# A change to a kernel

A Trainium2 kernel in Tile for eight cores. Each change is traced through the code before it is run; then its result is given, and at the end why.

## The inputs

From the reference program:

~~~python
D_MODEL = 1024
BATCH = 1
SEQ = 1024
DEPTH = 1
HEAD_DIM = 64
A_GROUPS = 12
A_WIDTH = A_GROUPS * HEAD_DIM
A_CHUNK = 128
B_BLOCKS = 12
B_WIDTH = 768
B_BLOCK_DIM = B_WIDTH // B_BLOCKS
B_CONV = 4
RG_C = 8.0
C_HEADS = 12
C_WIDTH = C_HEADS * HEAD_DIM
C_CONFIGS = ((128, 1), (512, 4), (2048, 16))
ATT_BLOCK = 128
N_BUCKETS = 32
MAX_DISTANCE = 2048
N_BRANCH = 3
D_FF = 2816
FFN_CONV = 3
EPS = 1e-6
NEG_INF = -1e30
IN_COLS = 2 * A_WIDTH + 2 * B_WIDTH + 3 * C_WIDTH + N_BRANCH * D_MODEL
kernel_name = "hybrid_gated_parallel_mixers"
_first_inputs = setup_float32
~~~

The reference program's inputs, by name, type and shape, before any split over the cores:

~~~text
x: bfloat16 [1, 1024, 1024]
c: bfloat16 [1, 1024]
w_ada: bfloat16 [1, 1024, 6144]
b_ada: bfloat16 [1, 6144]
norm1: bfloat16 [1, 1024]
w_in: bfloat16 [1, 1024, 8448]
a_ln: bfloat16 [1, 768]
a_ws: bfloat16 [1, 12, 128, 128]
a_bs: bfloat16 [1, 12, 128]
b_conv_w: bfloat16 [1, 4, 768]
b_conv_b: bfloat16 [1, 768]
b_wa: bfloat16 [1, 12, 64, 64]
b_ba: bfloat16 [1, 768]
b_wx: bfloat16 [1, 12, 64, 64]
b_bx: bfloat16 [1, 768]
b_lam: bfloat16 [1, 768]
rel_table: bfloat16 [32, 12]
p_a: bfloat16 [1, 768, 1024]
p_b: bfloat16 [1, 768, 1024]
p_c: bfloat16 [1, 768, 1024]
w_out: bfloat16 [1, 1024, 1024]
norm2: bfloat16 [1, 1024]
f_wgate: bfloat16 [1, 1024, 2816]
f_wup: bfloat16 [1, 1024, 2816]
f_conv_w: bfloat16 [1, 3, 2816]
f_conv_b: bfloat16 [1, 2816]
f_wdown: bfloat16 [1, 2816, 1024]
final_norm: bfloat16 [1024]
~~~

## The kernel

This version passes the check below. Parts that the changes do not touch are left out, as marked.

~~~python
import math
import numpy as np
import ml_dtypes
import concourse.bass as bass
from concourse import mybir
BF = mybir.dt.bfloat16
F32 = mybir.dt.float32
AF = mybir.ActivationFunctionType
OP = mybir.AluOpType
C8 = ("core_a", "core_b", "hbm")
GROUPS = [list(range(8))]
EPS = 1e-6
U_LEN = 1152
def input_shard_spec():
    return {
        "x": (None, C8, None),
        "f_wgate": (None, None, C8),
        "f_wup": (None, None, C8),
        "f_conv_w": (None, None, C8),
        "f_conv_b": (None, C8),
    }
def _bucket(dist):
    max_exact = 16
    d = np.maximum(dist, 1).astype(np.float32)
    large = max_exact + (np.log(d / max_exact) / np.log(2048 / max_exact) * 16).astype(np.int32)
    large = np.minimum(large, 31)
    return np.where(dist < max_exact, dist, large).astype(np.int32)
def _consts():
    bf = ml_dtypes.bfloat16
    y = np.arange(U_LEN)
# ... lines 31 to 42 left out
    ident = np.eye(128, dtype=np.float32)
    tri = np.triu(np.ones((128, 128), np.float32))
    ind = np.zeros((128, 768), np.float32)
    for g in range(12):
        ind[g, g * 64:(g + 1) * 64] = 1.0
    ones = np.ones((128, 128), np.float32)
    main = np.concatenate([ident, tri, ones, ident[::-1]], axis=1).astype(bf)
    side = np.concatenate([oh, ind], axis=1)[:36].astype(bf)
    return main, side
def kernel(tc, ins, outs):
    nc = tc.nc
    main_c, side_c = _consts()
    main_d = nc.inline_tensor(main_c, name="main_tab")
    side_d = nc.inline_tensor(side_c, name="side_tab")
    u_d = nc.dram_tensor("u_scratch", [2, U_LEN], F32)
    g2_d = nc.dram_tensor("g2_scratch", [1024], F32)
    x = ins["x"]
    out = outs[0]
    w_in = ins["w_in"][0].rearrange("(k p) n -> p k n", p=128)
    w_ada = ins["w_ada"][0].rearrange("(p j) n -> p j n", j=8)
    g = nc.gpsimd
    sy = nc.sync
    def after(dma, on):
        tc.add_manual_dep(dma.ins, on.ins.name, mybir.DependencyInfo(mybir.DependencyClass.Sync, mybir.DependencyReason.DATA), reason="hold back")
        return dma
    def bcast(dst, src, name, **pat):
        with tc.collective(replica_groups=GROUPS, shared_outs=[dst], sems=1, stream=name) as cc:
            (recv,) = cc.sems
            n = cc.remote_dma_broadcast_einops(dst, src, remote_sem=recv, **pat)
            cc.wait_inc(recv, n, acquire=[dst])
            return cc.last_trigger
    def a2a(dst, src, name):
        pat = "R p S f -> S p R f" if len(dst.shape) == 3 else "R p S b f -> S p R b f"
        return bcast(dst, src, name, rearrange=pat)
    def ag(dst, src, name):
        pat = "R p f -> S p R f" if len(dst.shape) == 3 else "R p b f -> S p R b f"
        return bcast(dst, src, name, repeat=pat)
    with tc.sbuf_pool(name="pers", bufs=1) as pers, \
# ... lines 81 to 84 left out
        def mm_tile(shape=(128, 512), dt=F32):
            return psm.tile(list(shape), dt, name="mm", tag="mm")
        def big_tile(shape, dt=F32):
            return pss.tile(list(shape), dt, name="sps", tag="s")
        tcount = [0]
        def t_tile(shape, dt=F32, i=None):
            if i is None:
                tcount[0] += 1
                i = tcount[0] % 2
            return pst.tile(list(shape), dt, name="tps", tag=f"t{i}")
        xo = pers.tile([128, 1024], BF, name="xo")
        sy.dma_start(xo[:], x[0, :, :])
        con = pers.tile([128, 512], BF, name="con")
        sy.dma_start(con[:], main_d[:, :])
        cT = pers.tile([128, 8], BF, name="cT")
        nc.scalar.dma_start(cT[:], ins["c"][:, :].rearrange("o (p j) -> p (o j)", j=8))
        ident, tri, ones, flip = (con[:, i * 128:(i + 1) * 128] for i in range(4))
        vra = pers.tile([32, 128], BF, name="vra")
        vr = pers.tile([32, 128], BF, name="vr")
        nc.vector.memset(vra[:], 0.0)
        nc.vector.memset(vr[:], 0.0)
        nc.scalar.dma_start(vra[0:8, :], ins["norm1"][0].rearrange("(k p) -> k p", p=128))
        pidS = nc.sync.partition_id()
        hpS = pidS % 6
        bs = pers.tile([12, 128], BF, name="bs")
        vr2 = pers.tile([4, 384], BF, name="vr2")
        nc.vector.memset(vr2[:], 0.0)
        ind = pers.tile([12, 768], BF, name="ind")
        g.dma_start(vr2[0:3, 0:352], ins["f_conv_w"][0])
        g.dma_start(vr2[3:4, 0:352], ins["f_conv_b"][:, :])
        g.dma_start(vr[8:16, :], ins["norm2"][0].rearrange("(k p) -> k p", p=128))
        mhalf = pers.tile([128, 8], F32, name="mhalf")
        nc.vector.memset(mhalf[:], -0.5)
        epsc = pers.tile([128, 1], F32, name="epsc")
        nc.vector.memset(epsc[:], EPS)
        vca = pers.tile([128, 32], F32, name="vca")
        vc = pers.tile([128, 32], F32, name="vc")
        vf = pers.tile([128, 3, 4], F32, name="vf")
        adaL = pers.tile([128, 6], F32, name="adaL")
        ada1 = pers.tile([128, 8, 2], F32, name="ada1")
        ada2 = pers.tile([128, 8, 4], F32, name="ada2")
        adaf = ada2[:].rearrange("p r i -> p (r i)")
        G1, SH2, SC2, G2 = (adaf[:, 8 * i:8 * i + 8] for i in range(4))
        SH1, SC1 = (ada1[:].rearrange("p r i -> p (r i)")[:, 8 * i:8 * i + 8] for i in range(2))
        s1 = pers.tile([128, 8], F32, name="s1")
        s2 = pers.tile([128, 8], F32, name="s2")
        g1h = pers.tile([128, 8], F32, name="g1h")
        sp4 = pers.tile([128, 2], F32, name="sp4")
        hb = pers.tile([128, 2], F32, name="hb")
        xTo = pers.tile([128, 8, 128], F32, name="xTo")
        identf = pers.tile([128, 128], F32, name="identf")
        wsT = pers.tile([128, 12, 128], BF, name="wsT")
        BB = pers.tile([128, 2, 1024], F32, name="BB", tag="BB")
        relx = pers.tile([36, 2], BF, name="relx")
        wab = pers.tile([128, 2, 128], BF, name="wab")
        aln = pers.tile([128, 768], BF, name="aln")
        fnb = pers.tile([128, 1024], BF, name="fnb")
        qz = pers.tile([128, 2, 1024], BF, name="qz", tag="QZ")
        wp = pers.tile([128, 3, 6, 1024], BF, name="wp", tag="A")
        wo = pers.tile([128, 8, 1024], BF, name="wo", tag="WO")
        wg = pers.tile([128, 8, 352], BF, name="wg")
        wu = pers.tile([128, 8, 352], BF, name="wu")
        bdst = pers.tile([128, 8, 128], BF, name="bdst")
        cdst = pers.tile([128, 8, 128], BF, name="cdst")
        tr = pers.tile([128, 2, 1024], F32, name="tr", tag="TM")
        vln = pers.tile([128, 768], BF, name="vln")
        oa = pers.tile([128, 768], BF, name="oa")
        oT = pers.tile([128, 2, 6, 128], BF, name="oT")
        st6 = pers.tile([128, 2, 6], F32, name="st6")
        mv = pers.tile([128, 2], F32, name="mv")
        ra = pers.tile([128, 1], F32, name="ra")
        x0 = pers.tile([128, 1], F32, name="x0")
# ... lines 157 to 160 left out
        with tc.sbuf_pool(name="ph1", bufs=1) as ph1:
            xnT = ph1.tile([128, 8, 1024], BF, name="xnT")
            wB = [ph1.tile([128, 8, 128], BF, name=f"wB{j}", tag=f"wB{j}") for j in range(4)]
            wT = ph1.tile([128, 8, 320], BF, name="wT")
            wG = ph1.tile([128, 8, 384], BF, name="wG")
            wsn = ph1.tile([128, 12, 128], BF, name="wsn")
            cond = ph1.tile([128, 8], BF, name="cond")
            with tc.sbuf_pool(name="ph0", bufs=1) as ph0:
                wada = ph0.tile([128, 8, 256], BF, name="wada")
                sy.dma_start(wada[:], w_ada[:, :, bass.ds(pidS * 256, 256)])
                xA = [ph0.tile([128, 8, 4, 128], BF, name=f"xA{i}") for i in range(2)]
                def load_b(j):
                    return sy.dma_start(wB[j][:], w_in[:, :, bass.ds(hpS * 128 + 1536 + 768 * j, 128)])
                sy.dma_start(vra[8:10, :], ins["b_ada"][:, bass.ds(pidS * 256, 256)].rearrange("o (s c) -> (o s) c", c=128))
# ... lines 175 to 185 left out
                junk = ph0.tile([128, 1024], BF, name="junk")
                ssq = ph0.tile([128, 4], F32, name="ssq")
# ... lines 188 to 192 left out
                th = ph0.tile([128, 8], F32, name="th")
                nc.vector.tensor_scalar(th[:], cT[:], -80.0, None, op0=OP.max)
                nc.scalar.activation(th[:], th[:], AF.Exp, scale=-1.0)
                xs = ph0.tile([128, 1024], BF, name="xs")
# ... lines 197 to 200 left out
                xT = ph0.tile([128, 8, 128], BF, name="xT")
# ... lines 202 to 228 left out
                side = pers.tile([36, U_LEN], BF, name="side", tag="AD")
# ... lines 230 to 235 left out
                after(sy.dma_start(wT[:, :, 192:320], w_in[:, :, bass.ds(hpS * 128 + 4608, 128)]), last)
                def wpart(b, hf):
                    nm = ("p_a", "p_b", "p_c")[b]
                    return lambda: sy.dma_start(wp[:, b, 3 * hf:3 * hf + 3], ins[nm][0].rearrange("(k p) n -> p k n", p=128)[:, 3 * hf:3 * hf + 3])
                def wopart(hf):
                    return lambda: sy.dma_start(wo[:, 4 * hf:4 * hf + 4], ins["w_out"][0].rearrange("(k p) n -> p k n", p=128)[:, 4 * hf:4 * hf + 4])
                wada2 = []
                def load_ada2():
                    for j in range(4):
                        wada2.append(ph1.tile([128, 2, 512], BF, name=f"wadb{j}", tag=f"wB{j}"))
                        d = sy.dma_start(wada2[j][:], w_ada[:, 2 * j:2 * j + 2, bass.ds(pidS * 512 + 2048, 512)])
                    return d
                after(sy.dma_start(wG[:], w_in[:, :, bass.ds(pidS * 384 + 5376, 384)]), last)
                after(sy.dma_start(wsn[:], ins["a_ws"][0].rearrange("g t s -> t g s")), last)
                after(sy.dma_start(bs[:], ins["a_bs"][0]), last)
                after(sy.dma_start(ind[:], side_d[0:12, U_LEN:]), last)
                loads = [
                    lambda: sy.dma_start(aln[:], ins["a_ln"][0:1, :].broadcast_to([128, 768])),
                ] + [wpart(0, 0), wpart(0, 1), load_ada2] + [wpart(b, hf) for b in (1, 2) for hf in range(2)] + [wopart(0), wopart(1)] + [
                    lambda: sy.dma_start(wg[:], ins["f_wgate"][0].rearrange("(k p) n -> p k n", p=128)),
                    lambda: sy.dma_start(wu[:], ins["f_wup"][0].rearrange("(k p) n -> p k n", p=128)),
                    lambda: sy.dma_start(fnb[:], ins["final_norm"][:].unsqueeze(0).broadcast_to([128, 1024])),
                ]
                def more(inst, n=1):
                    for _ in range(n):
                        if loads:
                            after(loads.pop(0)(), inst)
                def modulate(k):
                    src = xA[k // 4][:, :, k % 4, :]
                    dst = xnT[:, k, :].rearrange("p (r t) -> p r t", t=128)
                    if k % 4 == 2:
                        nc.scalar.activation(dst, src, AF.Identity, bias=SH1[:, k:k + 1], scale=s1[:, k:k + 1])
                    else:
                        nc.vector.tensor_scalar(dst, src, s1[:, k:k + 1], SH1[:, k:k + 1], op0=OP.mult, op1=OP.add)
                us = pers.tile([2, U_LEN], F32, name="us", tag="GD")
                mx = ph1
                def proj(w, n):
                    ps = mm_tile()
                    for k in range(8):
                        nc.tensor.matmul(ps[:], lhsT=w[:, k, :], rhs=xnT[:, k, n * 512:(n + 1) * 512], start=k == 0, stop=k == 7)
                    return ps
                xp = mx.tile([128, 3 + 1024], BF, name="xp")
                nc.vector.memset(xp[:, 0:3], 0.0)
                bps = [mm_tile() for n in range(2)]
                for hf in range(2):
                    for k in range(4 * hf, 4 * hf + 4):
                        modulate(k)
                    for n in range(2):
                        for k in range(4 * hf, 4 * hf + 4):
                            nc.tensor.matmul(bps[n][:], lhsT=wB[0][:, k, :], rhs=xnT[:, k, n * 512:(n + 1) * 512], start=k == 0, stop=k == 7)
                vps = t_tile((128, 32), BF)
                nc.tensor.transpose(vps[:], vr[:], ident[0:32, 0:32])
                nc.vector.tensor_copy(vc[:], vps[:])
                ps = t_tile((128, 12), BF)
                for t in range(3):
                    nc.tensor.transpose(ps[:, 4 * t:4 * t + 4], vr2[:, t * 128:(t + 1) * 128], ident[0:4, 0:4])
                nc.vector.tensor_copy(vf[:].rearrange("p t j -> p (t j)"), ps[:])
                nc.vector.tensor_copy(identf[:], ident)
                for n in range(2):
                    nc.scalar.activation(xp[:, 3 + n * 512:3 + (n + 1) * 512], bps[n][:], AF.Copy)
                lm = ph0.tile([128, 4], F32, name="lm")
                nc.vector.tensor_scalar(lm[:, 0:1], vc[:, 29:30], -1.0, 0.0, op0=OP.mult, op1=OP.max)
                nc.vector.scalar_tensor_tensor(lm[:, 1:2], lm[:, 0:1], 2.0, vc[:, 29:30], op0=OP.mult, op1=OP.add)
                nc.scalar.activation(lm[:, 2:3], lm[:, 1:2], AF.Exp, scale=-1.0)
                nc.scalar.activation(lm[:, 3:4], lm[:, 2:3], AF.Ln, bias=1.0)
                nc.vector.tensor_tensor(lm[:, 0:1], lm[:, 0:1], lm[:, 3:4], op=OP.add)
                nc.vector.tensor_scalar(sp4[:, 0:1], lm[:, 0:1], 4.0, None, op0=OP.mult)
                nc.vector.tensor_scalar(sp4[:, 1:2], lm[:, 0:1], -4.0, None, op0=OP.mult)
                nc.vector.tensor_scalar(hb[:], vc[:, 27:29], 0.5, None, op0=OP.mult)
                nc.scalar.preload_act_table_set("exp_and_others")
            with tc.sbuf_pool(name="mix", bufs=1, reuse_waits="tile") as mx:
                xb = mx.tile([128, 1024], BF, name="xb")
                c1 = mx.tile([128, 1024], F32, name="c1")
                av = mx.tile([128, 1024], F32, name="av")
                c2, xi = tr[:, 0, :], tr[:, 1, :]
                kT = mx.tile([128, 1024], BF, name="kT")
                gb = mx.tile([128, 1024], BF, name="gb")
                asrc = mx.tile([128, 8, 192], BF, name="asrc")
                vv = mx.tile([128, 8, 2, 65], BF, name="vv")
                bsrc = mx.tile([128, 8, 128], BF, name="bsrc")
                csrc = mx.tile([128, 8, 128], BF, name="csrc")
                gsrc = mx.tile([128, 8, 3, 128], BF, name="gsrc")
# ... lines 318 to 352 left out
                for h in range(2):
                    g.dma_start(BB[:, h, :], bass.AP(u_d, h * U_LEN, [[1, 128], [1, 1024]]))
                def gate(b, n, chunk):
                    ps = mm_tile()
                    for k in range(8):
                        nc.tensor.matmul(ps[:], lhsT=wG[:, k, b * 128:(b + 1) * 128], rhs=xnT[:, k, n * 512:(n + 1) * 512], start=k == 0, stop=k == 7)
                        if chunk and k % 2 == 1 and k < 7:
                            yield .53
                    more(nc.scalar.activation(gsrc[:, 4 * n:4 * n + 4, b, :], ps[:].rearrange("p (s t) -> p s t", t=128), AF.Tanh, scale=0.5))
                    yield .53
                nc.scalar.activation(c1[:], c1[:], AF.Sqrt)
                nc.scalar.preload_act_table_set("gelu_apprx_tanh_and_others")
                adst = pers.tile([128, 8, 192], BF, name="adst", tag="AD")
                gdst = pers.tile([128, 8, 3, 128], BF, name="gdst", tag="GD")
# ... lines 367 to 378 left out
                SP_, PB, PT, ST, OPS = {}, {}, {}, {}, {}
                at = tc.sbuf_pool(name="att", bufs=2)
                with at as at:
                    def S(qb):
                        w = (qb + 1) * 128
                        for h in range(2):
                            sps = SP_[h] = big_tile((128, 1024))
                            for n in range(0, w, 512):
                                e = min(n + 512, w)
                                nc.tensor.matmul(sps[:, n:e], lhsT=qz[:, h, qb * 128:(qb + 1) * 128], rhs=kT[:, n:e], start=True, stop=True)
                    SBT = {}
                    def TT(qb, h):
                        w = (qb + 1) * 128
                        if h == 0:
                            ST[qb] = at.tile([128, 4], F32, name="st")
                        sb = SBT[h] = at.tile([128, 1024], F32, name="sb")
                        nc.vector.tensor_tensor_reduce(sb[:, 0:w], SP_[h][:, 0:w], BB[:, h, 896 - qb * 128:1024], 1.0, 3e38, OP.add, OP.min, ST[qb][:, h:h + 1])
                    def E(qb, h):
                        w = (qb + 1) * 128
                        pb = PB[h] = at.tile([128, 1024], BF, name=f"pb{h}", bufs=1)
                        return nc.scalar.activation(pb[:, 0:w], SBT[h][:, 0:w], AF.Exp, bias=ST[qb][:, h:h + 1], scale=-1.0)
                    def T(qb, h):
                        w = (qb + 1) * 128
                        tps = t_tile((128, 1024), BF, h)
                        for kb in range(qb + 1):
                            nc.tensor.transpose(tps[:, kb * 128:(kb + 1) * 128], PB[h][:, kb * 128:(kb + 1) * 128], ident)
                        pt = PT[h] = at.tile([128, 1024], BF, name=f"pt{h}", bufs=1)
                        if h == 0:
                            nc.scalar.activation(pt[:, 0:w], tps[:, 0:w], AF.Copy)
                        else:
                            nc.vector.tensor_copy(pt[:, 0:w], tps[:, 0:w])
                    def PV(qb):
                        ops = t_tile((128, 2, 65), F32, 0)
                        for h in range(2):
                            for kb in range(qb + 1):
                                nc.tensor.matmul(ops[:, h, :], lhsT=PT[h][:, kb * 128:(kb + 1) * 128], rhs=vv[:, kb, h, :], start=kb == 0, stop=kb == qb)
                        nc.vector.reciprocal(ST[qb][:, 2:4], ops[:, :, 64])
                        nc.vector.tensor_tensor(csrc[:, qb, :].rearrange("p (h e) -> p h e", h=2), ops[:, :, 0:64],
                                                ST[qb][:, 2:4].unsqueeze(2).broadcast_to([128, 2, 64]), op=OP.mult)
                    tm2 = []
                    def filler():
# ... lines 420 to 432 left out
                        for q in range(2):
# ... lines 434 to 436 left out
                            nc.vector.tensor_tensor(wsT[:, q * 6:q * 6 + 6, :], ps[:].rearrange("p (g t) -> p g t", t=128),
                                                    tri.unsqueeze(1).broadcast_to([128, 6, 128]), op=OP.mult)
                            yield .4
                        aps2 = mm_tile((128, 8))
                        for s in range(4):
                            for j in range(8):
                                nc.tensor.matmul(aps2[:, s:s + 1], lhsT=wada2[j // 2][:, j % 2, s * 128:(s + 1) * 128], rhs=cond[:, j:j + 1], start=j == 0, stop=j == 7)
                        nc.vector.tensor_tensor(adaL[:, 2:6], aps2[:, 0:4], vc[:, 18:22], op=OP.add)
                        ag(ada2[:], adaL[:, 2:6], "ada2")
                        g.dma_start(g2_d[:].rearrange("(k p) -> p k", p=128), G2)
                        yield .8
                        for i in range(2):
                            ps = mm_tile((128, 384))
                            nc.tensor.matmul(ps[:], lhsT=bs[:], rhs=ind[:, i * 384:(i + 1) * 384], start=True, stop=False)
                            for gg in range(6):
                                gi = i * 6 + gg
                                nc.tensor.matmul(ps[:, gg * 64:(gg + 1) * 64], lhsT=wsT[:, gi, :], rhs=vln[:, gi * 64:(gi + 1) * 64], start=False, stop=gg == 5)
                            nc.vector.tensor_tensor(oa[:, i * 384:(i + 1) * 384].rearrange("p (r c) -> p r c", c=96), ps[:].rearrange("p (r c) -> p r c", c=96), adst[:, 4 * i:4 * i + 4, 0:96], op=OP.mult)
                            yield .5
                        to_channels(0, lambda j: oa[:, j * 128:(j + 1) * 128], ident)
                        yield .5
                        mgt = pers.tile([128, 2, 8, 128], F32, name="mgt", tag="TM")
                        tm2.append(mgt)
                        for b in range(2):
                            src = oT[:, 0] if b == 0 else bdst[:]
                            for c in range(4):
# ... lines 463 to 470 left out
                                yield .8
                    def to_channels(i, src, perm):
                        ps = mm_tile((128, 768), BF)
                        for j in range(6):
                            nc.tensor.transpose(ps[:, j * 128:(j + 1) * 128], src(j), perm)
                        nc.vector.tensor_copy(oT[:, i].rearrange("p k t -> p (k t)"), ps[:])
                        return oT[:, i]
                    fl = filler()
                    def fill(us):
                        while us > 0:
                            c = next(fl, None)
                            if c is None:
                                return
                            us -= c
                    order = [7, 6, 5, 4, 0, 3, 1, 2]
                    for t in range(8):
# ... lines 487 to 491 left out
                        for k in range(8):
                            nc.tensor.matmul(ps[:], lhsT=xnT[:, k, t * 128:(t + 1) * 128], rhs=wT[:, k, :], start=k == 0, stop=k == 7)
                        i_ = nc.scalar.activation(asrc[:, t, :], ps[:, 0:192], AF.Gelu_apprx_tanh)
                        nc.scalar.activation(vv[:, t, :, 0:64], ps[:, 192:320].rearrange("p (h e) -> p h e", h=2), AF.Copy)
                        if t in (0, 3, 6):
                            more(i_)
                    nc.scalar.preload_act_table_set("exp_and_others")
                    a2a(adst[:], asrc[:], "A")
                    fill(1.0)
                    E(7, 0)
                    E(7, 1)
                    quota = [2.4, 2.2, 2.2, 2.0, 2.0, 2.0, 2.0, 2.0]
                    for i, qb in enumerate(order):
                        nx = order[i + 1] if i < 7 else None
                        if nx is not None:
                            S(nx)
                            TT(nx, 0)
                            TT(nx, 1)
                        fill(quota[i] * .5)
                        T(qb, 0)
                        T(qb, 1)
                        if nx is not None:
                            E(nx, 0)
                        fill(quota[i] * .25)
                        if nx is not None:
                            E(nx, 1)
                        fill(quota[i] * .25)
                        PV(qb)
                    a2a(cdst[:], csrc[:], "C")
                    fill(99)
                    mgt = tm2[0]
                    while loads:
                        more(last)
        with tc.sbuf_pool(name="ph2", bufs=1, reuse_waits="tile") as p2:
            mg = mgt[:, 0]
            tm = mgt[:, 1]
            mgb = p2.tile([128, 8, 128], BF, name="mgb")
            nc.vector.tensor_scalar(g1h[:], G1, 0.5, None, op0=OP.mult)
            nc.vector.scalar_tensor_tensor(s2[:], SC2, 1.0, vc[:, 8:16], op0=OP.add, op1=OP.mult)
            src = to_channels(1, lambda j: cdst[:, j, :], flip)
            def ctile(c):
                return (mm_tile if c % 2 == 0 else t_tile)((128, 2, 128))
            for c in range(4):
                ps = ctile(c)
                sl = slice(2 * c, 2 * c + 2)
                for m in range(2):
                    for k in range(6):
                        nc.tensor.matmul(ps[:, m, :], lhsT=wp[:, 2, k, (2 * c + m) * 128:(2 * c + m + 1) * 128], rhs=src[:, k, :], start=k == 0, stop=k == 5)
                nc.vector.scalar_tensor_tensor(tm[:, sl, :], gflat[:, 16 + 2 * c:18 + 2 * c, :], 1.0, ps[:], op0=OP.add, op1=OP.mult)
                nc.vector.tensor_tensor(mgb[:, sl, :], mg[:, sl, :], tm[:, sl, :], op=OP.add)
            x1s = pers.tile([128, 2, 1024], F32, name="x1s", tag="BB")
            x1T = x1s[:, 0].rearrange("p (k t) -> p k t", t=128)
            sq = p2.tile([128, 8, 128], BF, name="sq")
            warm = p2.tile([128, 2], F32, name="warm")
            nc.scalar.activation(warm[:, 0:1], g1h[:, 0:1], AF.Abs)
            nc.scalar.activation(warm[:, 1:2], warm[:, 0:1], AF.Sqrt)
            for c in range(4):
                ps = ctile(c)
                for m in range(2):
                    mm = 2 * c + m
                    for k in range(8):
                        nc.tensor.matmul(ps[:, m, :], lhsT=wo[:, k, mm * 128:(mm + 1) * 128], rhs=mgb[:, k, :], start=k == 0, stop=k == 7)
                for m in range(2):
                    mm = 2 * c + m
                    nc.vector.scalar_tensor_tensor(x1T[:, mm, :], ps[:, m, :], g1h[:, mm:mm + 1], xTo[:, mm, :], op0=OP.mult, op1=OP.add)
                nc.scalar.activation(sq[:, 2 * c:2 * c + 2, :], x1T[:, 2 * c:2 * c + 2, :], AF.Square)
            ps = mm_tile((128, 128))
            for k in range(8):
                nc.tensor.matmul(ps[:], lhsT=ones, rhs=sq[:, k, :], start=k == 0, stop=k == 7)
            r2 = p2.tile([128, 128], F32, name="r2")
            nc.scalar.activation(r2[:], ps[:], AF.Sqrt, bias=epsc[:], scale=1.0 / 1024)
            nc.vector.reciprocal(r2[:], r2[:])
            nc.scalar.activation(warm[:, 0:1], warm[:, 1:2], AF.Gelu_apprx_tanh)
            xn2s = p2.tile([128, 8, 128], BF, name="xn2s")
            xn2 = [pers.tile([128, 8, 4, 128], BF, name="xn2a", tag="WO"), p2.tile([128, 8, 4, 128], BF, name="xn2b")]
            g2b = pers.tile([128, 1024], F32, name="g2b", tag="QZ")
            g.dma_start(g2b[:], g2_d[:].unsqueeze(0).broadcast_to([128, 1024]))
            x1 = x1s[:, 1]
            for hf in range(2):
                ps = t_tile((128, 512))
                for m in range(4):
                    nc.tensor.transpose(ps[:, m * 128:(m + 1) * 128], x1T[:, hf * 4 + m, :], identf[:])
                nc.scalar.activation(x1[:, hf * 512:(hf + 1) * 512], ps[:], AF.Copy)
            for hf in range(2):
                sl = slice(4 * hf, 4 * hf + 4)
                nc.vector.tensor_tensor(tm[:, sl, :], x1T[:, sl, :], r2[:].unsqueeze(1).broadcast_to([128, 4, 128]), op=OP.mult)
                for k in range(4 * hf, 4 * hf + 4):
                    if k % 2 == 0:
                        nc.scalar.activation(xn2s[:, k, :], tm[:, k, :], AF.Identity, bias=SH2[:, k:k + 1], scale=s2[:, k:k + 1])
                    else:
                        nc.vector.tensor_scalar(xn2s[:, k, :], tm[:, k, :], s2[:, k:k + 1], SH2[:, k:k + 1], op0=OP.mult, op1=OP.add)
                trx = ag(xn2[hf][:], xn2s[:, sl, :], f"Y{hf}")
            wd = p2.tile([128, 3, 8, 1024], BF, name="wd")
            wdr = ins["f_wdown"][0].rearrange("(r c) n -> c r n", r=8)
            for t, pw in enumerate((128, 128, 96)):
                for q in range(2):
                    after(sy.dma_start(wd[0:pw, t, 4 * q:4 * q + 4], wdr[t * 128:t * 128 + pw, 4 * q:4 * q + 4]), trx)
            with tc.sbuf_pool(name="ffn", bufs=2) as fp:
                hdst = []
                for t, pw in enumerate((128, 128, 96)):
                    gp = fp.tile([128, 2 + 1024], BF, name="gp")
                    hs = p2.tile([128, 8, 128], BF, name=f"hs{t}")
                    hd = p2.tile([128, 8, 128], BF, name=f"hd{t}")
                    hdst.append(hd)
                    if pw < 128:
                        nc.gpsimd.memset(hs[96:128], 0.0)
                    nc.vector.memset(gp[:, 0:2], 0.0)
                    for n in range(2):
                        sl = slice(n * 512, (n + 1) * 512)
                        pgu = [mm_tile(), big_tile((128, 512))]
                        for wi, wt in enumerate((wg, wu)):
                            for k in range(8):
                                nc.tensor.matmul(pgu[wi][0:pw, :], lhsT=wt[:, k, t * 128:t * 128 + pw], rhs=xn2[k // 4][:, 4 * n:4 * n + 4, k % 4, :], start=k == 0, stop=k == 7)
                            if wi == 0:
                                nc.scalar.activation(gp[0:pw, 2 + n * 512:2 + (n + 1) * 512], pgu[0][0:pw, :], AF.Copy)
                        cv = fp.tile([128, 512], F32, name="cv")
                        ge = fp.tile([128, 512], BF, name="ge")
                        nc.vector.tensor_scalar(cv[0:pw, :], gp[0:pw, 2 + n * 512:514 + n * 512], vf[0:pw, t, 2:3], None, op0=OP.mult)
                        nc.vector.scalar_tensor_tensor(cv[0:pw, :], gp[0:pw, 1 + n * 512:513 + n * 512], vf[0:pw, t, 1:2], cv[0:pw, :], op0=OP.mult, op1=OP.add)
                        nc.vector.scalar_tensor_tensor(cv[0:pw, :], gp[0:pw, n * 512:512 + n * 512], vf[0:pw, t, 0:1], cv[0:pw, :], op0=OP.mult, op1=OP.add)
                        nc.scalar.activation(ge[0:pw, :], cv[0:pw, :], AF.Gelu_apprx_tanh, bias=vf[0:pw, t, 3:4])
                        nc.vector.tensor_tensor(hs[0:pw, 4 * n:4 * n + 4, :].rearrange("p s t -> p (s t)"), ge[0:pw, :], pgu[1][0:pw, :], op=OP.mult)
                    a2a(hd[:], hs[:], f"H{t}")
                yps = [t_tile((128, 512), F32, n) for n in range(2)]
                for t, pw in enumerate((128, 128, 96)):
                    for n in range(2):
                        for r in range(8):
                            nc.tensor.matmul(yps[n][:], lhsT=hdst[t][0:pw, r, :], rhs=wd[0:pw, t, r, n * 512:(n + 1) * 512], start=t == 0 and r == 0, stop=t == 2 and r == 7)
                x2 = tm[:].rearrange("p k t -> p (k t)")
                sqj = mg[:, 0:4, :].rearrange("p k t -> p (k t)")
                sf = p2.tile([128, 4], F32, name="sf")
                for n in range(2):
                    sl = slice(n * 512, (n + 1) * 512)
                    nc.vector.tensor_tensor(x2[:, sl], yps[n][:], g2b[:, sl], op=OP.mult)
                    nc.vector.tensor_tensor(x2[:, sl], x2[:, sl], x1[:, sl], op=OP.add)
                    nc.scalar.activation(sqj, x2[:, sl], AF.Square, accum_out=sf[:, n:n + 1])
                nc.vector.tensor_scalar(sf[:, 2:3], sf[:, 0:1], sf[:, 1:2], 1.0 / 1024, op0=OP.add, op1=OP.mult)
                nc.vector.tensor_scalar(sf[:, 2:3], sf[:, 2:3], EPS, None, op0=OP.add)
                g.tensor_tensor(sf[:, 3:4], sf[:, 2:3], mhalf[:, 0:1], op=OP.pow)
                yo = p2.tile([128, 1024], BF, name="yo")
                fin = pers.tile([128, 8, 1024], BF, name="fin", tag="A")
                for n in range(2):
                    sl = slice(n * 512, (n + 1) * 512)
                    nc.vector.scalar_tensor_tensor(yo[:, sl], x2[:, sl], sf[:, 3:4], fnb[:, sl], op0=OP.mult, op1=OP.mult)
                ag(fin[:], yo[:], "F")
                sy.dma_start(out=out[0].rearrange("(r p) d -> p r d", p=128), in_=fin[:])
~~~

## The check

Each version is built for the chip and then run in the instruction-level simulator with its race detector on. The run must end, and the outputs must be finite and agree with the reference within bounds. A version can fail by a data race, a semaphore race, a deadlock, NaN or inf, wrong values, a read of memory that it has not written, or a refusal by the build. The simulator fills memory that was never written with NaN and refuses most reads of bytes that still belong to an earlier tile. Tile gives a tile its slot at its first write; tiles of one tag take their slots in the order in which the code first writes them, while other ready work may be reordered; a deadlock over slots is found when the kernel is built.

## Change 1, to the kernel above

~~~diff
--- before.py
+++ after.py
@@ -55,7 +55,6 @@
     main_d = nc.inline_tensor(main_c, name="main_tab")
     side_d = nc.inline_tensor(side_c, name="side_tab")
     u_d = nc.dram_tensor("u_scratch", [2, U_LEN], F32)
-    g2_d = nc.dram_tensor("g2_scratch", [1024], F32)
     x = ins["x"]
     out = outs[0]
     w_in = ins["w_in"][0].rearrange("(k p) n -> p k n", p=128)
@@ -112,6 +111,7 @@
         ind = pers.tile([12, 768], BF, name="ind")
         g.dma_start(vr2[0:3, 0:352], ins["f_conv_w"][0])
         g.dma_start(vr2[3:4, 0:352], ins["f_conv_b"][:, :])
+        g.dma_start(vr[0:8, :], ins["final_norm"][:].rearrange("(k p) -> k p", p=128))
         g.dma_start(vr[8:16, :], ins["norm2"][0].rearrange("(k p) -> k p", p=128))
         mhalf = pers.tile([128, 8], F32, name="mhalf")
         nc.vector.memset(mhalf[:], -0.5)
@@ -132,13 +132,11 @@
         sp4 = pers.tile([128, 2], F32, name="sp4")
         hb = pers.tile([128, 2], F32, name="hb")
         xTo = pers.tile([128, 8, 128], F32, name="xTo")
-        identf = pers.tile([128, 128], F32, name="identf")
         wsT = pers.tile([128, 12, 128], BF, name="wsT")
         BB = pers.tile([128, 2, 1024], F32, name="BB", tag="BB")
         relx = pers.tile([36, 2], BF, name="relx")
         wab = pers.tile([128, 2, 128], BF, name="wab")
         aln = pers.tile([128, 768], BF, name="aln")
-        fnb = pers.tile([128, 1024], BF, name="fnb")
         qz = pers.tile([128, 2, 1024], BF, name="qz", tag="QZ")
         wp = pers.tile([128, 3, 6, 1024], BF, name="wp", tag="A")
         wo = pers.tile([128, 8, 1024], BF, name="wo", tag="WO")
@@ -254,7 +252,6 @@
                 ] + [wpart(0, 0), wpart(0, 1), load_ada2] + [wpart(b, hf) for b in (1, 2) for hf in range(2)] + [wopart(0), wopart(1)] + [
                     lambda: sy.dma_start(wg[:], ins["f_wgate"][0].rearrange("(k p) n -> p k n", p=128)),
                     lambda: sy.dma_start(wu[:], ins["f_wup"][0].rearrange("(k p) n -> p k n", p=128)),
-                    lambda: sy.dma_start(fnb[:], ins["final_norm"][:].unsqueeze(0).broadcast_to([128, 1024])),
                 ]
                 def more(inst, n=1):
                     for _ in range(n):
@@ -290,7 +287,6 @@
                 for t in range(3):
                     nc.tensor.transpose(ps[:, 4 * t:4 * t + 4], vr2[:, t * 128:(t + 1) * 128], ident[0:4, 0:4])
                 nc.vector.tensor_copy(vf[:].rearrange("p t j -> p (t j)"), ps[:])
-                nc.vector.tensor_copy(identf[:], ident)
                 for n in range(2):
                     nc.scalar.activation(xp[:, 3 + n * 512:3 + (n + 1) * 512], bps[n][:], AF.Copy)
                 lm = ph0.tile([128, 4], F32, name="lm")
@@ -443,7 +439,6 @@
                                 nc.tensor.matmul(aps2[:, s:s + 1], lhsT=wada2[j // 2][:, j % 2, s * 128:(s + 1) * 128], rhs=cond[:, j:j + 1], start=j == 0, stop=j == 7)
                         nc.vector.tensor_tensor(adaL[:, 2:6], aps2[:, 0:4], vc[:, 18:22], op=OP.add)
                         ag(ada2[:], adaL[:, 2:6], "ada2")
-                        g.dma_start(g2_d[:].rearrange("(k p) -> p k", p=128), G2)
                         yield .8
                         for i in range(2):
                             ps = mm_tile((128, 384))
@@ -500,7 +495,7 @@
                     fill(1.0)
                     E(7, 0)
                     E(7, 1)
-                    quota = [2.4, 2.2, 2.2, 2.0, 2.0, 2.0, 2.0, 2.0]
+                    quota = [1.8, 1.6, 1.6, 1.4, 1.4, 1.3, 1.3, 1.3]
                     for i, qb in enumerate(order):
                         nx = order[i + 1] if i < 7 else None
                         if nx is not None:
@@ -520,6 +515,26 @@
                     a2a(cdst[:], csrc[:], "C")
                     fill(99)
                     mgt = tm2[0]
+                    sh2 = pers.tile([128, 8, 2], BF, name="sh2")
+                    sh2f = pers.tile([128, 8], F32, name="sh2f")
+                    bgu = pers.tile([128, 3, 2], F32, name="bgu")
+                    gbias = pers.tile([128, 3], F32, name="gbias")
+                    wsum = pers.tile([128, 3], F32, name="wsum")
+                    nc.vector.tensor_copy(sh2[:, :, 0], SH2)
+                    nc.vector.tensor_tensor(sh2f[:], SH2, sh2[:, :, 0], op=OP.subtract)
+                    nc.vector.tensor_copy(sh2[:, :, 1], sh2f[:])
+                    bps = big_tile((128, 3, 2, 2))
+                    nc.vector.memset(bps[:], 0.0)
+                    for t, pw in enumerate((128, 128, 96)):
+                        for wi, wt in enumerate((wg, wu)):
+                            for k in range(8):
+                                nc.tensor.matmul(bps[0:pw, t, wi, :], lhsT=wt[:, k, t * 128:t * 128 + pw], rhs=sh2[:, k, :], start=k == 0, stop=k == 7)
+                    nc.vector.tensor_copy(bgu[:], bps[:, :, :, 0])
+                    nc.vector.tensor_tensor(bgu[:], bgu[:], bps[:, :, :, 1], op=OP.add)
+                    nc.vector.tensor_tensor(wsum[:], vf[:, :, 0], vf[:, :, 1], op=OP.add)
+                    nc.vector.tensor_tensor(wsum[:], wsum[:], vf[:, :, 2], op=OP.add)
+                    nc.vector.tensor_tensor(wsum[:], wsum[:], bgu[:, :, 0], op=OP.mult)
+                    nc.vector.tensor_tensor(gbias[:], wsum[:], vf[:, :, 3], op=OP.add)
                     while loads:
                         more(last)
         with tc.sbuf_pool(name="ph2", bufs=1, reuse_waits="tile") as p2:
@@ -539,12 +554,12 @@
                         nc.tensor.matmul(ps[:, m, :], lhsT=wp[:, 2, k, (2 * c + m) * 128:(2 * c + m + 1) * 128], rhs=src[:, k, :], start=k == 0, stop=k == 5)
                 nc.vector.scalar_tensor_tensor(tm[:, sl, :], gflat[:, 16 + 2 * c:18 + 2 * c, :], 1.0, ps[:], op0=OP.add, op1=OP.mult)
                 nc.vector.tensor_tensor(mgb[:, sl, :], mg[:, sl, :], tm[:, sl, :], op=OP.add)
-            x1s = pers.tile([128, 2, 1024], F32, name="x1s", tag="BB")
-            x1T = x1s[:, 0].rearrange("p (k t) -> p k t", t=128)
+            x1T = pers.tile([128, 8, 128], F32, name="x1T", tag="BB")
+            xn2 = pers.tile([128, 4, 8, 256], BF, name="xn2", tag="A")
+            r2b = p2.tile([128, 8, 128], F32, name="r2b")
             sq = p2.tile([128, 8, 128], BF, name="sq")
-            warm = p2.tile([128, 2], F32, name="warm")
-            nc.scalar.activation(warm[:, 0:1], g1h[:, 0:1], AF.Abs)
-            nc.scalar.activation(warm[:, 1:2], warm[:, 0:1], AF.Sqrt)
+            ys = p2.tile([128, 8, 128], BF, name="ys")
+            nc.scalar.preload_act_table_set("natural_log_exp_and_others")
             for c in range(4):
                 ps = ctile(c)
                 for m in range(2):
@@ -554,33 +569,20 @@
                 for m in range(2):
                     mm = 2 * c + m
                     nc.vector.scalar_tensor_tensor(x1T[:, mm, :], ps[:, m, :], g1h[:, mm:mm + 1], xTo[:, mm, :], op0=OP.mult, op1=OP.add)
+                    if m == 0:
+                        nc.scalar.activation(ys[:, mm, :], x1T[:, mm, :], AF.Copy, scale=s2[:, mm:mm + 1])
+                    else:
+                        nc.vector.tensor_scalar(ys[:, mm, :], x1T[:, mm, :], s2[:, mm:mm + 1], None, op0=OP.mult)
+                ag(xn2[:, c], ys[:, 2 * c:2 * c + 2, :].rearrange("p k t -> p (k t)"), f"Y{c}")
                 nc.scalar.activation(sq[:, 2 * c:2 * c + 2, :], x1T[:, 2 * c:2 * c + 2, :], AF.Square)
             ps = mm_tile((128, 128))
             for k in range(8):
                 nc.tensor.matmul(ps[:], lhsT=ones, rhs=sq[:, k, :], start=k == 0, stop=k == 7)
             r2 = p2.tile([128, 128], F32, name="r2")
-            nc.scalar.activation(r2[:], ps[:], AF.Sqrt, bias=epsc[:], scale=1.0 / 1024)
-            nc.vector.reciprocal(r2[:], r2[:])
-            nc.scalar.activation(warm[:, 0:1], warm[:, 1:2], AF.Gelu_apprx_tanh)
-            xn2s = p2.tile([128, 8, 128], BF, name="xn2s")
-            xn2 = [pers.tile([128, 8, 4, 128], BF, name="xn2a", tag="WO"), p2.tile([128, 8, 4, 128], BF, name="xn2b")]
-            g2b = pers.tile([128, 1024], F32, name="g2b", tag="QZ")
-            g.dma_start(g2b[:], g2_d[:].unsqueeze(0).broadcast_to([128, 1024]))
-            x1 = x1s[:, 1]
-            for hf in range(2):
-                ps = t_tile((128, 512))
-                for m in range(4):
-                    nc.tensor.transpose(ps[:, m * 128:(m + 1) * 128], x1T[:, hf * 4 + m, :], identf[:])
-                nc.scalar.activation(x1[:, hf * 512:(hf + 1) * 512], ps[:], AF.Copy)
-            for hf in range(2):
-                sl = slice(4 * hf, 4 * hf + 4)
-                nc.vector.tensor_tensor(tm[:, sl, :], x1T[:, sl, :], r2[:].unsqueeze(1).broadcast_to([128, 4, 128]), op=OP.mult)
-                for k in range(4 * hf, 4 * hf + 4):
-                    if k % 2 == 0:
-                        nc.scalar.activation(xn2s[:, k, :], tm[:, k, :], AF.Identity, bias=SH2[:, k:k + 1], scale=s2[:, k:k + 1])
-                    else:
-                        nc.vector.tensor_scalar(xn2s[:, k, :], tm[:, k, :], s2[:, k:k + 1], SH2[:, k:k + 1], op0=OP.mult, op1=OP.add)
-                trx = ag(xn2[hf][:], xn2s[:, sl, :], f"Y{hf}")
+            nc.scalar.activation(r2[:], ps[:], AF.Ln, bias=epsc[:], scale=1.0 / 1024)
+            nc.scalar.activation(r2[:], r2[:], AF.Exp, scale=-0.5)
+            trx = ag(r2b[:], r2[:], "r2")
+            nc.scalar.preload_act_table_set("gelu_apprx_tanh_and_others")
             wd = p2.tile([128, 3, 8, 1024], BF, name="wd")
             wdr = ins["f_wdown"][0].rearrange("(r c) n -> c r n", r=8)
             for t, pw in enumerate((128, 128, 96)):
@@ -595,43 +597,64 @@
                     hdst.append(hd)
                     if pw < 128:
                         nc.gpsimd.memset(hs[96:128], 0.0)
-                    nc.vector.memset(gp[:, 0:2], 0.0)
+                    nc.vector.tensor_scalar(gp[:, 0:2], bgu[:, t, 0:1].broadcast_to([128, 2]), -1.0, None, op0=OP.mult)
                     for n in range(2):
                         sl = slice(n * 512, (n + 1) * 512)
                         pgu = [mm_tile(), big_tile((128, 512))]
                         for wi, wt in enumerate((wg, wu)):
                             for k in range(8):
-                                nc.tensor.matmul(pgu[wi][0:pw, :], lhsT=wt[:, k, t * 128:t * 128 + pw], rhs=xn2[k // 4][:, 4 * n:4 * n + 4, k % 4, :], start=k == 0, stop=k == 7)
+                                nc.tensor.matmul(pgu[wi][0:pw, :], lhsT=wt[:, k, t * 128:t * 128 + pw], rhs=xn2[:, k // 2, 4 * n:4 * n + 4, (k % 2) * 128:(k % 2) * 128 + 128], start=k == 0, stop=k == 7)
+                            pv = pgu[wi][0:pw, :].rearrange("p (s t) -> p s t", t=128)
                             if wi == 0:
-                                nc.scalar.activation(gp[0:pw, 2 + n * 512:2 + (n + 1) * 512], pgu[0][0:pw, :], AF.Copy)
+                                nc.vector.tensor_tensor(gp[0:pw, 2 + n * 512:2 + (n + 1) * 512].rearrange("p (s t) -> p s t", t=128), pv, r2b[0:pw, 4 * n:4 * n + 4, :], op=OP.mult)
                         cv = fp.tile([128, 512], F32, name="cv")
                         ge = fp.tile([128, 512], BF, name="ge")
-                        nc.vector.tensor_scalar(cv[0:pw, :], gp[0:pw, 2 + n * 512:514 + n * 512], vf[0:pw, t, 2:3], None, op0=OP.mult)
+                        up = fp.tile([128, 512], BF, name="up")
+                        nc.scalar.activation(cv[0:pw, :], gp[0:pw, 2 + n * 512:514 + n * 512], AF.Copy, scale=vf[0:pw, t, 2:3])
                         nc.vector.scalar_tensor_tensor(cv[0:pw, :], gp[0:pw, 1 + n * 512:513 + n * 512], vf[0:pw, t, 1:2], cv[0:pw, :], op0=OP.mult, op1=OP.add)
                         nc.vector.scalar_tensor_tensor(cv[0:pw, :], gp[0:pw, n * 512:512 + n * 512], vf[0:pw, t, 0:1], cv[0:pw, :], op0=OP.mult, op1=OP.add)
-                        nc.scalar.activation(ge[0:pw, :], cv[0:pw, :], AF.Gelu_apprx_tanh, bias=vf[0:pw, t, 3:4])
-                        nc.vector.tensor_tensor(hs[0:pw, 4 * n:4 * n + 4, :].rearrange("p s t -> p (s t)"), ge[0:pw, :], pgu[1][0:pw, :], op=OP.mult)
+                        nc.scalar.activation(ge[0:pw, :], cv[0:pw, :], AF.Gelu_apprx_tanh, bias=gbias[0:pw, t:t + 1])
+                        nc.vector.tensor_tensor(up[0:pw, :].rearrange("p (s t) -> p s t", t=128), pv, r2b[0:pw, 4 * n:4 * n + 4, :], op=OP.mult)
+                        nc.vector.scalar_tensor_tensor(hs[0:pw, 4 * n:4 * n + 4, :].rearrange("p s t -> p (s t)"), up[0:pw, :], bgu[0:pw, t, 1:2], ge[0:pw, :], op0=OP.add, op1=OP.mult)
                     a2a(hd[:], hs[:], f"H{t}")
-                yps = [t_tile((128, 512), F32, n) for n in range(2)]
-                for t, pw in enumerate((128, 128, 96)):
-                    for n in range(2):
-                        for r in range(8):
-                            nc.tensor.matmul(yps[n][:], lhsT=hdst[t][0:pw, r, :], rhs=wd[0:pw, t, r, n * 512:(n + 1) * 512], start=t == 0 and r == 0, stop=t == 2 and r == 7)
-                x2 = tm[:].rearrange("p k t -> p (k t)")
-                sqj = mg[:, 0:4, :].rearrange("p k t -> p (k t)")
-                sf = p2.tile([128, 4], F32, name="sf")
-                for n in range(2):
-                    sl = slice(n * 512, (n + 1) * 512)
-                    nc.vector.tensor_tensor(x2[:, sl], yps[n][:], g2b[:, sl], op=OP.mult)
-                    nc.vector.tensor_tensor(x2[:, sl], x2[:, sl], x1[:, sl], op=OP.add)
-                    nc.scalar.activation(sqj, x2[:, sl], AF.Square, accum_out=sf[:, n:n + 1])
-                nc.vector.tensor_scalar(sf[:, 2:3], sf[:, 0:1], sf[:, 1:2], 1.0 / 1024, op0=OP.add, op1=OP.mult)
-                nc.vector.tensor_scalar(sf[:, 2:3], sf[:, 2:3], EPS, None, op0=OP.add)
-                g.tensor_tensor(sf[:, 3:4], sf[:, 2:3], mhalf[:, 0:1], op=OP.pow)
-                yo = p2.tile([128, 1024], BF, name="yo")
-                fin = pers.tile([128, 8, 1024], BF, name="fin", tag="A")
-                for n in range(2):
-                    sl = slice(n * 512, (n + 1) * 512)
-                    nc.vector.scalar_tensor_tensor(yo[:, sl], x2[:, sl], sf[:, 3:4], fnb[:, sl], op0=OP.mult, op1=OP.mult)
-                ag(fin[:], yo[:], "F")
-                sy.dma_start(out=out[0].rearrange("(r p) d -> p r d", p=128), in_=fin[:])
+                nc.scalar.preload_act_table_set("natural_log_exp_and_others")
+                fin = [pers.tile([64, 8, 1024], BF, name="fin0", tag="WO"), pers.tile([64, 8, 1024], BF, name="fin1", tag="A")]
+                for q in range(2):
+                    tk = slice(64 * q, 64 * q + 64)
+                    yps = [(t_tile((128, 4, 64), F32, i) if q == 0 else mm_tile((128, 4, 64))) for i in range(2)]
+                    x2T = fp.tile([128, 8, 64], F32, name="x2T", tag="cv")
+                    x2f = fp.tile([128, 8, 64], BF, name="x2f", tag="ge")
+                    sq2 = fp.tile([128, 8, 64], BF, name="sq2", tag="up")
+                    sp = big_tile((64, 1))
+                    op_ = big_tile((64, 1024), BF)
+                    sf = p2.tile([64, 1], F32, name=f"sf{q}")
+                    yo = fp.tile([64, 1024], BF, name="yo", tag="gp")
+                    def down(m, ts):
+                        for t in ts:
+                            pw = (128, 128, 96)[t]
+                            for r in range(8):
+                                nc.tensor.matmul(yps[m // 4][:, m % 4, :], lhsT=wd[0:pw, t, r, m * 128:(m + 1) * 128], rhs=hdst[t][0:pw, r, tk], start=t == 0 and r == 0, stop=t == 2 and r == 7)
+                    def post(m):
+                        nc.vector.scalar_tensor_tensor(x2T[:, m, :], yps[m // 4][:, m % 4, :], G2[:, m:m + 1], x1T[:, m, tk], op0=OP.mult, op1=OP.add)
+                        nc.vector.tensor_scalar(x2f[:, m, :], x2T[:, m, :], vc[:, m:m + 1], None, op0=OP.mult)
+                        if m % 4 == 3:
+                            nc.scalar.activation(sq2[:, m - 3:m + 1, :], x2T[:, m - 3:m + 1, :], AF.Square)
+                    def turn(m):
+                        nc.tensor.transpose(op_[:, m * 128:(m + 1) * 128], x2f[:, m, :], ident)
+                        nc.tensor.matmul(sp[:], lhsT=sq2[:, m, :], rhs=ones[:, 0:1], start=m == 0, stop=m == 7)
+                    if q == 0:
+                        for m in range(8):
+                            down(m, (0, 1, 2))
+                            post(m)
+                    else:
+                        for m in range(8):
+                            down(m, (0, 1, 2))
+                            post(m)
+                    for m in range(8):
+                        turn(m)
+                    nc.scalar.activation(sf[:], sp[:], AF.Ln, bias=epsc[0:64, :], scale=1.0 / 1024)
+                    nc.scalar.activation(sf[:], sf[:], AF.Exp, scale=-0.5)
+                    nc.vector.tensor_scalar(yo[:, 0:512], op_[:, 0:512], sf[:], None, op0=OP.mult)
+                    nc.scalar.activation(yo[:, 512:], op_[:, 512:], AF.Copy, scale=sf[:])
+                    ag(fin[q][:], yo[:], f"F{q}")
+                    sy.dma_start(out=out[0].rearrange("(r b p) d -> b p r d", b=2, p=64)[q], in_=fin[q][:])
~~~

### Trace

1. Hunks in order.
 - `g2_d` removed. `vr[0:8, :]` gets `final_norm` on the gpsimd queue.
 - `identf` and `fnb` removed, with the `identf` copy and the last entry of `loads`. The `g2_d` store goes, and `quota` gets smaller.
 - After `fill(99)`: `sh2`, `sh2f`, `bgu`, `gbias`, `wsum` in `pers`; `bps` in PSUM tag "s"; 48 matmuls on `wg`/`wu`.
 - ph2: `x1T` (tag BB), `xn2` `[128,4,8,256]` (tag A), `r2b`, `ys`; gathers Y0 to Y3 and r2; Ln/Exp for the rsqrt.
 - FFN: `gp` head holds minus the bias, `r2b` scaling, `up`, `gbias`.
 - Tail: channel-major down projection in two 64-token halves; `yps` in t0/t1, then mm; `op_`, `sp` in tag "s"; `fin0` (WO), `fin1` (A); gathers F0, F1.

2. `vr`. `nc.vector.memset(vr[:], 0.0)` precedes the new DMA, which fills rows 0-7; norm2 fills rows 8-15. `vc` comes from `nc.tensor.transpose(vps[:], vr[:], ...)` traced after both, so `vc[:, m]` holds final_norm[128m+p]. Before the change the printed reads of `vc` use 8:16, 18:22 and 27:30; columns 0-7 were zero then and had no printed reader. Closed.

3. Removed names. `g2b`, `x1s`, `warm`, `xn2s`, `fnb` and `identf` have no printed reader left. `trx` is reassigned by the r2 gather, so the hold on the `wd` loads survives.

4. Are `wg` and `wu` written before the new matmuls? Those matmuls stand above `while loads: more(last)`. After the change `loads` has 1+2+1+4+2+2 = 12 entries, with `wg` and `wu` at pops 11 and 12. Printed pops: `gate` calls `more` once each, six if all (b, n) run; t = 0, 3, 6 give three. That is 9, leaving `wopart(1)`, `wg`, `wu`. The branch lines 318-352, 367-378 and 487-491 are left out and can hold more pops; `more(inst, n=1)` has an `n` that no printed call uses. If fewer than 12 pops happen, the matmuls read unwritten `wu`, and with fewer than 11 unwritten `wg` too. The printed lines do not decide this; it stays open as a possible read of unwritten memory.

5. Bias block. `bps` is 12 fp32 per partition in one bank. The memset covers 128 partitions; groups (t, wi) run one after another, 8 matmuls of N=2 each, start at k=0. The Trainium skill's PSUM page says `first_mm` clears bits over the bank and quadrants, not data, so finished columns survive. At t=2, pw=96, rows 96-127 keep the memset zero. `tensor_copy` takes column 0; `tensor_tensor` adds column 1, one PSUM input. `sh2` is a high/low bf16 split of SH2, and both halves are written before the matmuls. `SH2` comes from `ada2`, gathered inside `filler` before `fill(99)` ends. `vf` is finite in rows 96-127 because `vr2` was zeroed over 384 columns.

6. Is the folded algebra right? Old: g = Wᵀ(x1·s2·r + SH2). New: `ys` = x1·s2, gathered, matmul, times `r2b`; the bias b = Wᵀ·SH2 enters in `gbias` = (w0+w1+w2)·b + conv bias. At token 0 the taps w0 and w1 see `gp[:, 0:2]` = -b, so w·(-b) + w·b = 0, which is the zero pad. At token 1 only w0 sees the pad. From token 2 on, all taps read true columns. Up branch: (`up` + b_u)·`ge`. After the wi loop `pv` is `pgu[1]`, the up tile. Correct.

7. Layout of `xn2`. `xn2[:, c]` is `[128,8,256]`, three dims, so `ag` uses "R p f -> S p R f" with the source `[128,256]` = two k blocks. The read `xn2[:, k // 2, 4n:4n+4, (k % 2)*128:...]`: k=0 gives c 0, offset 0; k=5 gives c 2, offset 128; k=7 gives c 3, offset 128. Correct. `r2b[p, R, t]` is indexed the same way by token; `ones` makes the sum equal on all partitions. r = exp(-0.5·ln(mean+eps)), correct.

8. Slot reuse. Tag A: `wp` (36864 bytes), `xn2` (16384), `fin1` (16384). The last `wp` reader is the b=2 loop ahead of Y0. The last `xn2` reader is t=2, n=1, ahead of H2 and therefore of F1. Tag WO: `wo` then `fin0`, with `wo` read before the FFN. Tag BB: `BB` is last read in `TT`, before `x1T`. The peers' writes go through `shared_outs=[dst]`, the same route that the old `fin` on tag A took; the difference is that Y0-Y3 name slices of one tile. Each slice is disjoint and each acquires its own `dst`, so no two writers meet.

9. FFN tags, bufs=2: cv/x2T 2048 bytes each, ge/x2f 1024, up/sq2 1024, gp 2052 against yo 2048. `up` adds 2 KiB in all; `xn2b` (8 KiB), `fnb` (2 KiB) and the old `yo` (2 KiB) leave. Space shrinks.

10. Tail, q=0. `down(m, (0,1,2))` runs 24 matmuls into `yps[m // 4][:, m % 4, :]`, start at t=0, r=0, stop at t=2, r=7; groups in one bank are consecutive, so no open group is cleared. Does `post(m)` collide with `down(m+1)` in that bank? Tile serializes two engines on a bank within one tensor, and both use the same tile. m=0 starts bank t0, m=4 bank t1, m=7 ends. q=1 uses mm tiles.

11. `turn(m)`. Output `[64,128]` bf16 from `[128,64]` bf16 with a 128×128 identity; unit step and even runs, so the Trainium skill's pairwise transpose writes land in place. Could its bit clearing hurt the open `sp` group? `op_` and `sp` are separate tiles, hence separate banks if tag "s" has two slots; its pool line is left out. `S` issues both heads' tiles before either `TT`, which suggests two but does not prove it. `op_` is 2048 bytes, one bank.

12. Output maths. `post`: yps·G2[:, m] + x1T[:, m, tk]; d = 128m+p in all three (the removed store used "(k p) -> p k"). Squares precede the final_norm scale. `sf` is [64,1], `epsc[0:64]` matches. ACT reads PSUM bf16 and writes SBUF; Copy with a `[P,1]` scale fits func(scale·in+bias), and the page allows pointer operands for scale. Rows r·128 + 64q + p match "(r b p) d -> b p r d". F0 and F1 write different tiles, and the two output DMAs cover disjoint rows.

13. Engine legality. The gpsimd engine touches no PSUM in the printed lines: its only compute there is the memset of `hs[96:128]`. New VectorE instructions have at most one PSUM input. All new operands start at partition 0, so no quadrant mismatch arises.

14. Weighing. No certain fault was found. The riskiest new access is the read of `wg`/`wu` above the draining loop: it needs 12 pops, 9 are printed, and the rest depends on lines left out. Next come the slice-wise gathers into one tile. Apart from the slot count of tag "s", the algebra, indices, banks and slots close on printed lines, `shared_outs=[dst]` and the sequential groups in `down` among them. The forecast is a pass, with a read of unwritten memory as the chief alternative.

Verdict before the run: it passes the check (chance of passing: 66 in 100).

### Result

The version passed the check.

## Why change 1 passed

A near version was refused by the build:

~~~text
ValueError: Not enough space for pool "ffn" with 24.0625 kb per partition, max_allocated=0 in MemoryType.SB. There was 3.15625 kb per partition left
Pool allocated at kernel.py:666
~~~

From that version to this one:

~~~diff
--- before.py
+++ after.py
@@ -619,15 +619,15 @@
                     a2a(hd[:], hs[:], f"H{t}")
                 nc.scalar.preload_act_table_set("natural_log_exp_and_others")
-                fin = [pers.tile([64, 8, 1024], BF, name="fin0", tag="WO"), p2.tile([64, 8, 1024], BF, name="fin1")]
+                fin = [pers.tile([64, 8, 1024], BF, name="fin0", tag="WO"), pers.tile([64, 8, 1024], BF, name="fin1", tag="A")]
                 for q in range(2):
                     tk = slice(64 * q, 64 * q + 64)
                     yps = [(t_tile((128, 4, 64), F32, i) if q == 0 else mm_tile((128, 4, 64))) for i in range(2)]
-                    x2T = fp.tile([128, 8, 64], F32, name="x2T")
-                    x2f = fp.tile([128, 8, 64], BF, name="x2f")
-                    sq2 = fp.tile([128, 8, 64], BF, name="sq2")
+                    x2T = fp.tile([128, 8, 64], F32, name="x2T", tag="cv")
+                    x2f = fp.tile([128, 8, 64], BF, name="x2f", tag="ge")
+                    sq2 = fp.tile([128, 8, 64], BF, name="sq2", tag="up")
                     sp = big_tile((64, 1))
                     op_ = big_tile((64, 1024), BF)
                     sf = p2.tile([64, 1], F32, name=f"sf{q}")
-                    yo = fp.tile([64, 1024], BF, name="yo")
+                    yo = fp.tile([64, 1024], BF, name="yo", tag="gp")
                     def down(m, ts):
                         for t in ts:
~~~

The near version broke on SBUF space in the tail. The near version put `fin1` in `p2` (8 blocks of 1024 bf16, 16 KiB per partition) and gave `x2T`, `x2f`, `sq2` and `yo` tags of their own in `fp`. With `bufs=2` those four tags ask for 2 × (2 + 1 + 1 + 2) = 12 KiB. The build then refused: "ffn" needed 24.0625 kb and 3.15625 kb was left, 20.90625 kb short.

The passing version moves `fin1` to `tag="A"`, whose slot already holds the larger `wp`, which frees 16 KiB in `p2`. It also gives the four tail tiles `tag="cv"`, `"ge"`, `"up"`, `"gp"`, which brings "ffn" down to about 12.06 kb. Together that is 28 KiB against a lack of 20.90625 kb, leaving about 7.1 kb; either move alone would not do. The rule, that tiles of one tag share slots sized to the largest, is Tile's; the limit is from the message.

The sharing is sound. `xn2`, the earlier tile of tag A, is last read by the FFN matmuls, which H2 and so F1 depend on. The order of first writes in tag A, `wp`, `xn2`, `fin1`, is the code's order.

On a chip. No chip run of this version is shown, and a pass in the simulator leaves that open.

The trace in hindsight. The forecast was right. Step 9 decided it only in part: it found the shared FFN tags, and step 8 the tag A slot for `fin1`, but neither added the tail up against what separate tags would cost. One incomplete step: step 9, "`up` adds 2 KiB in all; `xn2b` (8 KiB), `fnb` (2 KiB) and the old `yo` (2 KiB) leave. Space shrinks." lists no additions in `p2`: `r2b` takes 4 KiB and `ys` 2 KiB there, though `xn2s` (2 KiB) and `identf` (0.5 KiB) leave too, so the sum still shrinks and the step's conclusion holds. Step 6 is too exact: `gp` is bf16, so the pad holds a rounded -b while `gbias` uses the fp32 b, and the two cancel only to bf16 rounding.

Steps 4 and 11 rested on left-out lines; the pass settles that `wg` and `wu` were written before the bias matmuls, and that tag "s" has room for `sp` and `op_`.

To carry over. When a change adds late tiles to a full SBUF, add up each pool with `bufs` counted, and for every tile placed on an older tag check that the last read of the tile whose slot it needs does not wait, through data or a pinned engine order, for the new tile's first write.
